# A change to a kernel

A Trainium2 kernel in Tile for eight cores. Each change is traced through the code before it is run; then its result is given, and at the end why.

## The inputs

From the reference program:

~~~python
D_MODEL = 2048
BATCH = 1
SEQ = 256
DEPTH = 2
HEAD_DIM = 128
N_A = DEPTH // 2
N_B = DEPTH - N_A
N_HEADS_A = 12
N_KV_A = 2
HPG_A = N_HEADS_A // N_KV_A
CMP_LEN = 32
CMP_STRIDE = 16
CMP_HIDDEN = 256
SLC_BLK = 64
N_SEL = 16
WIN_A = 512
Q_BLK_A = 64
DIL_CONFIGS = ((128, 1), (512, 4), (2048, 16))
N_DIL_GROUPS = len(DIL_CONFIGS)
DIL_HEADS = 4
N_KV_B = DIL_HEADS
Q_BLK_B = 128
N_MEM = 256
N_MEM_HEADS = 4
D_FF = -(-(8 * D_MODEL) // (3 * 256)) * 256
ROPE_THETA = 10000.0
EPS = 1e-6
NEG_INF = -1e30
TINY = 1e-30
A_Q = N_HEADS_A * HEAD_DIM
A_KV = 6 * N_KV_A * HEAD_DIM
A_GATE = 3 * N_HEADS_A
MEM_Q = N_MEM_HEADS * HEAD_DIM
A_IN = A_Q + A_KV + A_GATE + MEM_Q
A_OUT_IN = A_Q + MEM_Q
B_Q = N_DIL_GROUPS * DIL_HEADS * HEAD_DIM
B_IN = B_Q + MEM_Q
B_OUT_IN = DIL_HEADS * HEAD_DIM + MEM_Q
kernel_name = "yoco_nsa_dilated_mem_swiglu"
~~~

The reference program's inputs, by name, type and shape, before any split over the cores:

~~~text
x: bfloat16 [1, 256, 2048]
mem: bfloat16 [1, 256, 2048]
a_norm_attn: bfloat16 [1, 2048]
a_w_in: bfloat16 [1, 2048, 3620]
a_gate_bias: bfloat16 [1, 36]
a_cmp_pe_k: bfloat16 [1, 32, 128]
a_cmp_w1_k: bfloat16 [1, 4096, 256]
a_cmp_w2_k: bfloat16 [1, 256, 128]
a_cmp_pe_v: bfloat16 [1, 32, 128]
a_cmp_w1_v: bfloat16 [1, 4096, 256]
a_cmp_w2_v: bfloat16 [1, 256, 128]
a_norm_mem: bfloat16 [1, 2048]
a_w_mem_kv: bfloat16 [1, 2048, 1024]
a_w_out: bfloat16 [1, 2048, 2048]
a_norm_ffn: bfloat16 [1, 2048]
a_w_gate: bfloat16 [1, 2048, 5632]
a_w_up: bfloat16 [1, 2048, 5632]
a_w_down: bfloat16 [1, 5632, 2048]
kv_norm: bfloat16 [2048]
w_kv_shared: bfloat16 [2048, 1024]
b_norm_attn: bfloat16 [1, 2048]
b_w_in: bfloat16 [1, 2048, 2048]
b_norm_mem: bfloat16 [1, 2048]
b_w_mem_kv: bfloat16 [1, 2048, 1024]
b_w_out: bfloat16 [1, 1024, 2048]
b_norm_ffn: bfloat16 [1, 2048]
b_w_gate: bfloat16 [1, 2048, 5632]
b_w_up: bfloat16 [1, 2048, 5632]
b_w_down: bfloat16 [1, 5632, 2048]
final_norm: bfloat16 [2048]
~~~

## The kernel

This version passes the check below. Parts that the changes do not touch are left out, as marked.

~~~python
import numpy as np
import ml_dtypes
import concourse.bass as bass
from concourse import mybir
S8 = ("core_a", "core_b", "hbm")
BF = mybir.dt.bfloat16
H = mybir.dt.float16
HS = 1.0 / 16
F32 = mybir.dt.float32
ACT = mybir.ActivationFunctionType
OP = mybir.AluOpType
X = mybir.AxisListType.X
G8 = [list(range(8))]
D = 2048
KT = 16
T = 128
FF = 704
EPS = 1e-6
# ... lines 19 to 82 left out
def kernel(tc, ins, outs):
    nc = tc.nc
    out = outs[0]
    V, A, P, PE = nc.vector, nc.scalar, nc.gpsimd, nc.tensor
# ... lines 87 to 94 left out
    with tc.sbuf_pool(name="sb", bufs=1) as sb, tc.sbuf_pool(name="wk", bufs=2) as wk, \
# ... lines 96 to 98 left out
        def ld(o, i):
            return nc.sync.dma_start(out=o, in_=i)
        def lds(o, i):
            return nc.scalar.dma_start(out=o, in_=i)
        def ldw(o, i, depth=3):
            d = nc.sync.dma_start(out=o, in_=i)
            if len(chain) >= depth:
                tc.add_manual_dep(d.ins, chain[-depth].ins.name, SY, reason="paced load")
            chain.append(d)
            return d
        def bank(name, dt=F32):
            return ps.tile([128, 512 if dt == F32 else 1024], dt, name=name, tag="b", bufs=8)
        xin = [wk.tile([128, D], BF, name=f"xin{h}", tag="xin") for h in range(2)]
        ident = sb.tile([128, 128], BF, name="ident")
        gsrc0 = sb.tile([16, 128], BF, name="gsrc0")
        gsrc = sb.tile([86, 128], BF, name="gsrc")
        cs = sb.tile([128, 2, 256], F32, name="cs")
        fl = sb.tile([128, 6], F32, name="fl")
# ... lines 117 to 129 left out
        ld(wkt[:], win[:, :, bass.ds(ok_, 128)])
        wv = sb.tile([128, KT, 64], BF, name="wv")
        ov = sp * 64 + (sp // 4) * 256 + 2304
        ld(wv[:], win[:, :, bass.ds(ov, 64)])
        ld(fl[:], fl_d[bass.ds(sp, 1)].rearrange("a p f -> p (a f)"))
        ld(cs[:].rearrange("p a t -> p (a t)"), cs_d[:, :])
# ... lines 136 to 147 stand in the diff
        for i, n in enumerate("kv"):
            ld(w1[:, i], ins[f"a_cmp_w1_{n}"][0].rearrange("(l p) c -> p l c", p=128))
        wg = sb.tile([128, KT, 36], BF, name="wg")
        ld(wg[:], win[:, :, 3072:3108])
        gb = sb.tile([1, 36], BF, name="gb")
        ld(gb[:], ins["a_gate_bias"][:, :])
        hm = sb.tile([96, 6], F32, name="hm")
        ld(hm[:], hm_d[:, :])
        masks = sb.tile([128, MEND], BF, name="masks")
        ld(masks[:, 0:MB0], mk_d[bass.ds(sp, 1)].rearrange("a p f -> p (a f)")[:, 0:MB0])
        for i, n in enumerate("kv"):
# ... lines 159 to 169 stand in the diff
        def load_wout(l):
            kt = 16 if l == "a" else 8
            t = sb.tile([128, kt, 256], BF, name=f"wout{l}", tag="wq")
            src = ins[f"{l}_w_out"][0].rearrange("(k p) c -> p k c", p=128)
            for k in range(0, kt, 4):
                ldw(t[:, k:k + 4], src[:, k:k + 4])
# ... lines 176 to 185 left out
            wdt = sb.tile([128, 6, D], BF, name=f"wdown{l}", tag="wdown")
# ... lines 187 to 196 left out
        identh = sb.tile([128, 128], H, name="identh")
# ... lines 198 to 202 left out
        mhalf = sb.tile([128, 1], F32, name="mhalf")
        V.memset(mhalf[:], -0.5)
        onesf = sb.tile([128, 128], F32, name="onesf")
# ... lines 206 to 208 left out
        ones8 = onesf[0:8, :]
        def warm(n):
            p = bank("warm")
            for _ in range(n):
                PE.matmul(p[:, 0:512], lhsT=ident[:], rhs=ident[:].unsqueeze(1).to_broadcast([128, 4, 128]), start=True, stop=True)
        qpadb = [sb.tile([128, 16, 32], H, name=f"qpadb{h}") for h in range(2)]
# ... lines 215 to 224 stand in the diff
            PE.transpose(tp[:, 0:86], gsrc[:], ident[0:86, 0:86])
            V.tensor_copy(gains[:], tp[:, 0:86])
        _, g_mem, g_kv, g_b, g_memb = (gains[:, 16 * i:16 * i + 16] for i in range(5))
        g_ffa, g_ffb, g_fin = (gains[:, 80 + 2 * i:82 + 2 * i] for i in range(3))
        def rope_base(i, h):
            t = wk.tile([128, 2, 128], F32, name="rt", tag="rt", bufs=4)
            tok = slice(128 * h, 128 * h + 128)
            P.tensor_scalar(out=t[:, 0], in0=cs[:, 0, tok], scalar1=fl[:, 2 * i:2 * i + 1], scalar2=fl[:, 2 * i + 1:2 * i + 2],
                            op0=OP.mult, op1=OP.add)
            P.tensor_scalar(out=t[:, 1], in0=cs[:, 1, tok], scalar1=fl[:, 2 * i:2 * i + 1], scalar2=None, op0=OP.mult)
            return t
# ... lines 236 to 258 stand in the diff
                for k in range(8):
# ... lines 260 to 272 stand in the diff
            rxc[h] = rc_
        def prep_r(h):
            rb_ = wk.tile([128, 128], F32, name=f"rxb{h}", tag=f"r{h}", bufs=1)
            bcast_col(rxc[h][:], rb_[:])
            rxb[h] = rb_
        def blend(pst, n, dst):
            tb = wk.tile([128, 256], H, name="blt", tag="blt", bufs=1)
            A.activation(out=tb[:, 0:n * 128], in_=pst, func=ACT.Copy)
# ... lines 281 to 289 stand in the diff
        def mem_norm(h):
# ... lines 291 to 301 stand in the diff
                    PE.transpose(tpx[:, k], sh[:, 128 * (8 * j + k):128 * (8 * j + k) + 128], identh[:])
                A.activation(out=memT[:, 8 * j:8 * j + 8, tok], in_=tpx[:], func=ACT.Copy)
        def mem_kv(l, dst):
            p = bank("mkv")
            for k in range(KT):
                PE.matmul(p[:, 0:256], lhsT=wmem[l][:, k].bitcast(H), rhs=memT[:, k], start=(k == 0), stop=(k == KT - 1))
            blend(p[:, 0:256], 2, dst)
        def rope(pst, n, tab):
            a = wk.tile([128, 2, 128], F32, name="ra", tag="ra")
            b = wk.tile([128, 2, 128], F32, name="rb", tag="rb", bufs=1)
            p3 = pst.rearrange("p (i t) -> p i t", i=n)
            co, si = (tab[:, j].unsqueeze(1).to_broadcast([128, n, 128]) for j in range(2))
            V.tensor_tensor(out=b[0:64, 0:n], in0=p3[64:128], in1=si[64:128], op=OP.mult)
            V.tensor_tensor(out=b[64:128, 0:n], in0=p3[0:64], in1=si[0:64], op=OP.mult)
            V.tensor_tensor(out=a[:, 0:n], in0=p3, in1=co, op=OP.mult)
            return a, b
# ... lines 318 to 332 stand in the diff
            hsrc = hT[h]
            hb = wk.tile([128, 2, T], H, name="hb", tag="hb", bufs=1)
            sqt = wk.tile([128, 2, T], BF, name="sqt", tag="sqt", bufs=1)
            if gain is None:
                V.tensor_scalar(out=hb[:], in0=hsrc[:], scalar1=HS, scalar2=None, op0=OP.mult)
# ... lines 338 to 341 left out
            bcast(cc, sems[0], b[key, h][:], hb[:], repeat="R p f t -> S p R f t")
# ... lines 343 to 345 left out
            s1 = wk.tile([1, T], F32, name="s1", tag="s1", bufs=1)
            A.activation(out=s1[:], in_=p[0:1, 0:T], func=ACT.Copy)
            bcast(cc, sems[1], b[sskey, h][:], s1[:], repeat="R p f -> S (R p) f")
        def out_proj(h, o, w, nh):
            p = bank("op")
            for f in range(2):
                for k in range(nh):
# ... lines 353 to 368 stand in the diff
            th = wk.tile([128, 2, T], F32, name="th", tag="th", bufs=1)
            def mulr(o, i, sl, n, dst, f32):
                rb = r[sl].unsqueeze(1).to_broadcast([sl.stop - sl.start, n, 128])
                if f32:
                    V.tensor_tensor(out=o[dst], in0=i, in1=rb, op=OP.mult)
                else:
                    V.scalar_tensor_tensor(out=o[dst], in0=i, scalar=0.5 * HS, in1=rb, op0=OP.mult, op1=OP.mult)
            al = slice(0, 128)
            if pr == 0:
                mulr(gr, G[:, 0:2], al, 2, al, True)
                A.activation(out=th[:], in_=gr[:], func=ACT.Tanh, scale=0.5)
                mulr(ur, U[hi, 0:2], hi, 2, lo, False)
                mulr(ur, U[lo, 1:3], lo, 2, hi, False)
            elif pr == 1:
                mulr(gr, G[:, 2:4], al, 2, al, True)
                A.activation(out=th[:], in_=gr[:], func=ACT.Tanh, scale=0.5)
                mulr(ur, U[hi, 2:4], hi, 2, lo, False)
                mulr(ur[:, 0:1], U[lo, 3:4], lo, 1, hi, False)
                mulr(ur[:, 1:2], W[lo, 0:1], lo, 1, hi, False)
            else:
                V.tensor_scalar(out=gr[hi, 1], in0=r[hi], scalar1=0.0, scalar2=None, op0=OP.mult)
                mulr(gr[:, 0:1], W[:, 2:3], al, 1, al, True)
                mulr(gr[:, 1:2], U[lo, 0:1], lo, 1, lo, True)
                A.activation(out=th[:], in_=gr[:], func=ACT.Tanh, scale=0.5)
                V.tensor_scalar(out=ur[hi, 1], in0=r[hi], scalar1=0.0, scalar2=None, op0=OP.mult)
                mulr(ur, W[hi, 0:2], hi, 2, lo, False)
# ... lines 395 to 401 stand in the diff
            for s4 in range(2):
                p = bank("dn")
                for ks in (range(5), (5,)):
# ... lines 405 to 415 left out
            bcast(cc, sem, b["dn", h, f][:], part[:], rearrange="R p S t -> S p R t")
# ... lines 417 to 422 left out
        def mem_attn(qpads, kvm, osend, nh0):
            sc = bank("scm")
            for m in range(4):
                for i, qp in enumerate(qpads):
                    PE.matmul(sc[32 * m:32 * m + 32, 0:256], lhsT=qp[:, m], rhs=kvm[:, m, :], start=(i == 0), stop=(i == len(qpads) - 1))
            yield
            st = wk.tile([128, 4], F32, name="stm", tag="stm")
            V.reduce_max(out=st[:, 0:1], in_=sc[:, 0:256], axis=X)
            V.tensor_scalar(out=st[:, 1:2], in0=st[:, 0:1], scalar1=-SCALE, scalar2=None, op0=OP.mult)
            pm = wk.tile([128, 256], H, name="pmm", tag="pmm")
# ... lines 433 to 445 stand in the diff
                for kt in range(2):
                    PE.matmul(po[:, 16 * m:16 * m + 16], lhsT=kvm[:, 4 + m, 128 * kt:128 * kt + 128],
                              rhs=pts[:, kt, 32 * m:32 * m + 16], start=(kt == 0), stop=(kt == 1))
            yield
            V.tensor_copy(osend[:, nh0:nh0 + 4, :].rearrange("p a b -> p (a b)"), po[:, 0:64])
        ba = {}
        for h in range(2):
            ba["q", h] = xtile("a", "q", h, [128, 8, 4, 16])
            ba["kv", h] = xtile("a", "kv", h, [128, 8, 2, 128])
            ba["v", h] = xtile("a", "v", h, [128, 8, 64])
            ba["o", h] = xtile("a", "o", h, [128, 8, 16, 16])
            ba["hg", h] = xtile("a", "hg", h, [128, 8, 2, T])
# ... lines 458 to 463 stand in the diff
        gates = []
        with tc.collective(replica_groups=G8, shared_outs=[t[:] for t in ba.values()], sems=15) as cc:
            sem = iter(cc.sems)
# ... lines 467 to 474 left out
            def kv_proj(h):
                tok = slice(128 * h, 128 * h + 128)
                p = bank("kvp")
                for i, xx in enumerate((xT, xlo)):
                    for k in range(KT):
                        PE.matmul(p[:, 0:128], lhsT=wkt[:, k], rhs=xx[:, k, tok], start=(k == 0 and i == 0), stop=(k == KT - 1 and i == 1))
                for k in range(KT):
                    PE.matmul(p[:, 128:192], lhsT=xT[:, k, tok], rhs=wv[:, k], start=(k == 0), stop=(k == KT - 1))
                r_tabs(h)
                kvs = wk.tile([128, 2, 128], H, name="kvs", tag="kvs")
                vs = wk.tile([128, 64], H, name="vs", tag="vs")
                a, b = rope(p[:, 0:128], 1, rta[h][0])
                V.tensor_tensor(out=a[:, 0], in0=a[:, 0], in1=b[:, 0], op=OP.add)
                A.activation(out=kvs[:, 0], in_=a[:, 0], func=ACT.Copy)
                A.activation(out=vs[:], in_=p[:, 128:192], func=ACT.Copy, scale=rxc[h][:])
                V.tensor_tensor(out=kvs[:, 1], in0=a[:, 0], in1=kvs[:, 0], op=OP.subtract)
                bcast(cc, next(sem), ba["kv", h][:], kvs[:], repeat="R p w f -> S p R w f")
                bcast(cc, next(sem), ba["v", h][:], vs[:], repeat="R p f -> S p R f")
            def q_proj(h):
                tok = slice(128 * h, 128 * h + 128)
                p = bank("qp")
                for i in range(2):
                    for j, xx in enumerate((xT, xlo)):
                        for k in range(KT):
                            PE.matmul(p[:, 128 * i:128 * i + 128], lhsT=wq[:, k, 128 * i:128 * i + 128], rhs=xx[:, k, tok], start=(k == 0 and j == 0), stop=(k == KT - 1 and j == 1))
                qs = wk.tile([128, 8, 2, 2, 16], H, name="qs", tag="qs")
                a, b = rope(p[:, 0:256], 2, rta[h][1])
                V.tensor_tensor(out=a[:], in0=a[:], in1=b[:], op=OP.add)
                a4 = a[:].rearrange("p i (s t) -> p i s t", s=8)
                qv = qs[:].rearrange("p s w i t -> p w i s t")
                A.activation(out=qv[:, 0], in_=a4, func=ACT.Copy)
                V.tensor_tensor(out=qv[:, 1], in0=a4, in1=qv[:, 0], op=OP.subtract)
                bcast(cc, next(sem), ba["q", h][:], qs[:].rearrange("p s w i t -> p s (w i) t"), rearrange="R p S i t -> S p R i t")
# ... lines 508 to 528 left out
            def comp_hid(h):
# ... lines 530 to 545 left out
                hs = wk.tile([128, 64], H, name="hs", tag="hs", bufs=1)
                if nb == 7:
                    V.memset(hs[:], 0.0)
                V.tensor_copy(hs[:].rearrange("p (a n) -> p a n", a=4)[:, :, 0:n2], p[:, 0:64].rearrange("p (a n) -> p a n", a=4)[:, :, 0:n2])
                bcast(cc, next(sem), ba["hid", h][:], hs[:], repeat="R p f -> S p R f")
            def attn_a(h):
# ... lines 552 to 559 stand in the diff
                nb, b0 = (7, 0) if h == 0 else (8, 7)
                nblk = NB0 if h == 0 else NB
                kvt = [ba["kv", i] for i in range(nk)]
                moff = (MA0, MA1)[h]
                coff = (MC0, MC1)[h]
                ql = [[qc[:, w, 6 * g:6 * g + 6].rearrange("p h t -> p (h t)") for w in range(2)] for g in range(2)]
                scs = []
                for g in range(2):
                    sc = bank("sca")
                    PE.matmul(sc[0:96, 0:2 * n], lhsT=ident[0:96, 0:96], rhs=masks[0:96, moff:moff + n].unsqueeze(1).to_broadcast([96, 2, n]), start=True, stop=False)
                    for br in range(2):
                        for kt in range(nk):
                            o = br * n + kt * 128
# ... lines 573 to 590 stand in the diff
                                           in1=hr[:].rearrange("p (a n) -> p a n", a=4)[:, :, g * nb:g * nb + nb], op0=OP.add, op1=OP.mult)
                p = bank("cps")
                for g in range(2):
                    for ht in range(2):
# ... lines 595 to 602 stand in the diff
                    o = 16 * g
                    PE.matmul(sc2[0:96, o:o + nblk], lhsT=ident[0:96, 0:96], rhs=masks[0:96, coff:coff + nblk], start=True, stop=False)
# ... lines 605 to 622 stand in the diff
                V.tensor_scalar(out=sca, in0=sca, scalar1=1.0, scalar2=None, op0=OP.min)
                dgs, pts = [], []
                pt2 = bank("ptc")
# ... lines 626 to 643 stand in the diff
                for g in range(2):
                    og = po[:, 96 * g:96 * g + 96]
                    for br in range(2):
                        for kt in range(nk):
                            i = br * nk + kt
# ... lines 649 to 672 stand in the diff
            bcast(cc, next(sem), ba["mem"][:], mss[0][:], repeat="R p f -> S p R f")
            for h in range(2):
                gate(h)
            fold(wmem[1], g_memb)
            mem_kv(1, mss[1][:])
            wdna = load_dn("a")
            ld(masks[:, MB0:], mk_d[bass.ds(sp, 1)].rearrange("a p f -> p (a f)")[:, MB0:])
            winb = sb.tile([128, KT, 256], BF, name="winb", tag="xT")
# ... lines 681 to 688 stand in the diff
        woutb = load_wout("b")
        bb = {}
        for h in range(2):
            for f in range(2):
                bb["dn", h, f] = xtile("a", f"dn{f}", h, [128, 8, T])
            bb["h2", h] = xtile("a", "h2", h, [128, 8, 2, T])
            bb["ss2", h] = xtile("a", "ss2", h, [8, T], F32)
            bb["q", h] = xtile("b", "q", h, [128, 8, 2, 16])
            bb["kv", h] = xtile("b", "kv", h, [128, 8, 128])
            bb["o", h] = xtile("b", "o", h, [128, 8, 8, 16])
        bb["mem"] = sb.tile([128, 8, 256], H, name="mem_allb", tag="mem_all")
        with tc.collective(replica_groups=G8, shared_outs=[t[:] for t in bb.values()], sems=15) as cc:
# ... lines 701 to 726 stand in the diff
            def attn_b(h):
                qa = bb["q", h]
                nk = h + 1
                n = 128 * nk
                moff = (MB0, MB1)[h]
                os_ = sb.tile([128, 8, 16], H, name=f"osendb{h}")
# ... lines 733 to 735 left out
                st = wk.tile([128, 16], F32, name="stb", tag="stb")
                for g in range(3):
                    sc = bank("scb")
                    PE.matmul(sc[:, 0:n], lhsT=ident[:], rhs=masks[:, moff + g * n:moff + g * n + n], start=True, stop=False)
                    for hh in range(4):
                        for kt in range(nk):
                            PE.matmul(sc[32 * hh:32 * hh + 32, 128 * kt:128 * kt + 128], lhsT=qpadb[h][:, 4 * g + hh], rhs=kvt[kt][:, hh, :],
                                      start=False, stop=(kt == nk - 1))
# ... lines 744 to 749 stand in the diff
                V.tensor_scalar(out=st[:, 4:5], in0=st[:, 3:4], scalar1=-1e20, scalar2=-SCALE, op0=OP.max, op1=OP.mult)
                pr = wk.tile([128, 3, 256], H, name="prb", tag="xin")
# ... lines 752 to 788 stand in the diff
            fold(wkvb, g_kv)
# ... lines 790 to 801 stand in the diff
            bc["ss", h] = xtile("b", "ss", h, [8, T], F32)
            for f in range(2):
                bc["dn", h, f] = xtile("b", f"dn{f}", h, [128, 8, T])
            bc["h2", h] = xtile("b", "h2", h, [128, 8, 2, T])
            bc["ss2", h] = xtile("b", "ss2", h, [8, T], F32)
        with tc.collective(replica_groups=G8, shared_outs=[t[:] for t in bc.values()], sems=12) as cc:
            sem = iter(cc.sems)
            for h in range(2):
                out_proj(h, bb["o", h], woutb, 8)
                send_h(cc, bc, [next(sem), next(sem)], h, g_ffb, "hg", "ss")
            ffn_pair(cc, bc, bc, wgub, wdnb, sem, g_fin, True)
            def final(h):
                p = bank("str")
                PE.matmul(p[:, 0:1], lhsT=bc["ss2", h][:], rhs=ones8[:, 0:1], start=True, stop=True)
                rc = wk.tile([128, 2], F32, name="rc", tag="rc")
# ... lines 817 to 819 left out
                for j in range(2):
                    tpx = bank("tpf", H).rearrange("p (k t) -> p k t", k=8)
# ... lines 822 to 833 left out
            send_h(cc, bc, [next(sem), next(sem)], 1, g_fin, "h2", "ss2")
            final(1)
~~~

## The check

Each version is built for the chip and then run in the instruction-level simulator with its race detector on. The run must end, and the outputs must be finite and agree with the reference within bounds. A version can fail by a data race, a semaphore race, a deadlock, NaN or inf, wrong values, a read of memory that it has not written, or a refusal by the build. The simulator fills memory that was never written with NaN and refuses most reads of bytes that still belong to an earlier tile. Tile gives a tile its slot at its first write; tiles of one tag take their slots in the order in which the code first writes them, while other ready work may be reordered; a deadlock over slots is found when the kernel is built.

## Change 1, to the kernel above

~~~diff
--- before.py
+++ after.py
@@ -136,12 +136,16 @@
         wq = sb.tile([128, KT, 256], BF, name="wq")
         oq = sp * 256 + ((sp + 2) // 8) * 1572
         ld(wq[:], win[:, :, bass.ds(oq, 256)])
+        early = sb.tile([128, 6 * D], H, name="early", tag="wdown")
+        memin = [early[:, 8192 + 2048 * h:10240 + 2048 * h].bitcast(BF) for h in range(2)]
+        for h in range(2):
+            ld(memin[h], ins["mem"][0, 128 * h:128 * h + 128, :])
         pes = sb.tile([8, 128], BF, name="pes")
         ld(pes[0:4, :], ins["a_cmp_pe_k"][0])
         ld(pes[4:8, :], ins["a_cmp_pe_v"][0])
         for i in range(4):
             ld_gain(i)
-        xo = wk.tile([128, 2, 256], BF, name="xo", tag="pr")
+        xo = wk.tile([128, 2, 256], BF, name="xo", tag="qc")
         ld(xo[:], ins["x"][0, :, bass.ds(sp * 256, 256)].rearrange("(t p) c -> p t c", p=128))
         w1 = sb.tile([128, 2, 4, 256], BF, name="w1")
         w2 = sb.tile([128, 2, 2, 128], BF, name="w2")
@@ -159,11 +163,6 @@
             ld(w2[:, i], ins[f"a_cmp_w2_{n}"][0].rearrange("(t p) c -> p t c", p=128))
         for i in range(4, 8):
             ld_gain(i)
-        memin = []
-        for h in range(2):
-            t = wk.tile([128, D], BF, name=f"memin{h}", tag="xin")
-            ldw(t[:], ins["mem"][0, 128 * h:128 * h + 128, :])
-            memin.append(t)
         wmem = [sb.tile([128, KT, 128], BF, name="wmema", tag="wmem"), sb.tile([128, KT, 128], BF, name="wmemb", tag="wkt")]
         def load_wmem(l):
             ldw(wmem[l][:], ins["ab"[l] + "_w_mem_kv"][0].rearrange("(k p) c -> p k c", p=128))
@@ -215,10 +214,11 @@
         for h in range(2):
             P.memset(qpadb[h][:], 0.0)
         qpad = [t[:, 0:8].rearrange("p (w m) t -> p w m t", w=2) for t in qpadb]
-        tp = bank("tpg", BF)
-        PE.transpose(tp[:, 0:16], gsrc0[:], ident[0:16, 0:16])
         g_at = sb.tile([128, 16], F32, name="g_at")
-        V.tensor_copy(g_at[:], tp[:, 0:16])
+        def g_at_rows():
+            tp = bank("tpg", BF)
+            PE.transpose(tp[:, 0:16], gsrc0[:], ident[0:16, 0:16])
+            V.tensor_copy(g_at[:], tp[:, 0:16])
         gains = sb.tile([128, 86], F32, name="gains")
         def gain_rows():
             tp = bank("tpg", BF)
@@ -236,23 +236,23 @@
         def rope_scale(t, rb):
             V.tensor_tensor(out=t[:], in0=t[:], in1=rb.unsqueeze(1).to_broadcast([128, 2, 128]), op=OP.mult)
         def bcast_col(col, dst):
-            dgf = wk.tile([128, 128], F32, name="dgf", tag="dgf", bufs=1)
+            dgf = wk.tile([128, 128], F32, name="dgf", tag="rb", bufs=1)
             V.tensor_scalar(out=dgf[:], in0=ident[:], scalar1=col, scalar2=None, op0=OP.mult)
             p = bank("rbp")
             PE.matmul(p[:, 0:128], lhsT=onesf[:], rhs=dgf[:], start=True, stop=True)
             V.tensor_copy(dst, p[:, 0:128])
         xT = sb.tile([128, KT, 256], H, name="xT", tag="xT")
-        early = sb.tile([128, 6 * D], H, name="early", tag="wdown")
         xlo = early[:, 0:4096].rearrange("p (k t) -> p k t", k=KT)
         memT = early[:, 4096:8192].rearrange("p (k t) -> p k t", k=KT)
-        ctile = early[:, 8192:10240].bitcast(F32).rearrange("p (a t) -> p a t", a=4)
+        ctile = sb.tile([128, 4, 256], F32, name="ctile", tag="h2_all0")
         hT = [sb.tile([128, 2, T], F32, name=f"hT{h}") for h in range(2)]
         rxb, rxc = {}, {}
         def prep_x(h):
             tok = slice(128 * h, 128 * h + 128)
             ss = wk.tile([128, 4], F32, name="ssx")
-            def sq():
-                A.activation(out=memT[:, :, tok], in_=xin[h][:].rearrange("p (k t) -> p k t", k=KT), func=ACT.Square, accum_out=ss[:, 0:1])
+            if h == 0:
+                V.scalar_tensor_tensor(out=memT[:, :, tok], in0=xin[h][:].rearrange("p (k t) -> p k t", k=KT), scalar=1.0,
+                                       in1=xin[h][:].rearrange("p (k t) -> p k t", k=KT), op0=OP.mult, op1=OP.mult, accum_out=ss[:, 0:1])
             banks = []
             for j in range(2):
                 tpx = bank("tpx", BF).rearrange("p (k t) -> p k t", k=8)
@@ -260,13 +260,13 @@
                     PE.transpose(tpx[:, k], xin[h][:, 128 * (8 * j + k):128 * (8 * j + k) + 128], ident[:])
                 banks.append(tpx)
             if h == 0:
-                sq()
+                g_at_rows()
             for k in range(KT):
                 A.activation(out=xT[:, k, tok], in_=banks[k // 8][:, k % 8], func=ACT.Copy, scale=g_at[:, k:k + 1])
             for k in range(KT):
                 V.scalar_tensor_tensor(out=xlo[:, k, tok], in0=banks[k // 8][:, k % 8], scalar=g_at[:, k:k + 1], in1=xT[:, k, tok], op0=OP.mult, op1=OP.subtract)
             if h == 1:
-                sq()
+                A.activation(out=memT[:, :, tok], in_=xin[h][:].rearrange("p (k t) -> p k t", k=KT), func=ACT.Square, accum_out=ss[:, 0:1])
             rc_ = sb.tile([128, 1], F32, name=f"rxc{h}")
             V.tensor_scalar(out=ss[:, 1:2], in0=ss[:, 0:1], scalar1=1.0 / D, scalar2=EPS, op0=OP.mult, op1=OP.add)
             P.tensor_tensor(out=rc_[:], in0=ss[:, 1:2], in1=mhalf[:], op=OP.pow)
@@ -281,9 +281,8 @@
             tq = bank("tpb", H)
             for i in range(n):
                 PE.transpose(tq[:, 128 * i:128 * i + 128], tb[:, 128 * i:128 * i + 128], identh[:])
-            vv = wk.tile([128, 256], H, name="blv", tag="blv", bufs=1)
-            V.tensor_scalar(out=vv[:, 0:n * 128], in0=tq[:, 0:n * 128], scalar1=fl[:, 5:6], scalar2=None, op0=OP.mult)
-            V.scalar_tensor_tensor(out=dst, in0=tb[:, 0:n * 128], scalar=fl[:, 4:5], in1=vv[:, 0:n * 128], op0=OP.mult, op1=OP.add)
+            V.tensor_scalar(out=dst, in0=tq[:, 0:n * 128], scalar1=fl[:, 5:6], scalar2=None, op0=OP.mult)
+            V.scalar_tensor_tensor(out=dst, in0=tb[:, 0:n * 128], scalar=fl[:, 4:5], in1=dst, op0=OP.mult, op1=OP.add)
         def fold(t, g):
             for k in range(KT):
                 V.tensor_scalar(out=t[:, k].bitcast(H), in0=t[:, k], scalar1=g[:, k:k + 1], scalar2=None, op0=OP.mult)
@@ -291,11 +290,11 @@
             tok = slice(128 * h, 128 * h + 128)
             src = memin[h]
             ss = wk.tile([128, 2], F32, name="ss")
-            A.activation(out=memT[:, :, tok], in_=src[:].rearrange("p (k t) -> p k t", k=KT), func=ACT.Square, accum_out=ss[:, 0:1])
+            A.activation(out=memT[:, :, tok], in_=src.rearrange("p (k t) -> p k t", k=KT), func=ACT.Square, accum_out=ss[:, 0:1])
             V.tensor_scalar(out=ss[:, 1:2], in0=ss[:, 0:1], scalar1=1.0 / D, scalar2=EPS, op0=OP.mult, op1=OP.add)
             P.tensor_tensor(out=ss[:, 1:2], in0=ss[:, 1:2], in1=mhalf[:], op=OP.pow)
-            sh = src[:].bitcast(H)
-            V.tensor_scalar(out=sh, in0=src[:], scalar1=ss[:, 1:2], scalar2=None, op0=OP.mult)
+            sh = src.bitcast(H)
+            V.tensor_scalar(out=sh, in0=src, scalar1=ss[:, 1:2], scalar2=None, op0=OP.mult)
             for j in range(2):
                 tpx = bank("tph", H).rearrange("p (k t) -> p k t", k=8)
                 for k in range(8):
@@ -318,15 +317,22 @@
         def bcast(cc, sem, o, i, **kw):
             inc = cc.remote_dma_broadcast_einops(o, i, remote_sem=sem, **kw)
             cc.wait_inc(sem, inc, acquire=[o])
-        def stat_r(ssall, name):
-            p = bank("str")
-            PE.matmul(p[:, 0:1], lhsT=ssall[:], rhs=ones8[:, 0:1], start=True, stop=True)
-            rc = wk.tile([128, 2], F32, name="rcs", tag="rc")
-            V.tensor_scalar(out=rc[:, 0:1], in0=p[:, 0:1], scalar1=HS * HS / D, scalar2=HS * HS * EPS, op0=OP.mult, op1=OP.add)
-            P.tensor_tensor(out=rc[:, 1:2], in0=rc[:, 0:1], in1=mhalf[:], op=OP.pow)
-            r = wk.tile([128, 128], F32, name=name, tag="r" + name[-1], bufs=1)
-            bcast_col(rc[:, 1:2], r[:])
-            return r
+        class Stat:
+            def __init__(self, ssall, name):
+                self.ss, self.name = ssall, name
+            def a(self):
+                p = bank("str")
+                PE.matmul(p[:, 0:1], lhsT=self.ss[:], rhs=ones8[:, 0:1], start=True, stop=True)
+                rc = wk.tile([128, 2], F32, name="rcs", tag="rc")
+                V.tensor_scalar(out=rc[:, 0:1], in0=p[:, 0:1], scalar1=HS * HS / D, scalar2=HS * HS * EPS, op0=OP.mult, op1=OP.add)
+                P.tensor_tensor(out=rc[:, 1:2], in0=rc[:, 0:1], in1=mhalf[:], op=OP.pow)
+                self.dgf = wk.tile([128, 128], F32, name="dgf", tag="rb", bufs=1)
+                V.tensor_scalar(out=self.dgf[:], in0=ident[:], scalar1=rc[:, 1:2], scalar2=None, op0=OP.mult)
+            def b(self):
+                self.r = wk.tile([128, 128], F32, name=self.name, tag="r" + self.name[-1], bufs=1)
+                p = bank("rbp")
+                PE.matmul(p[:, 0:128], lhsT=onesf[:], rhs=self.dgf[:], start=True, stop=True)
+                V.tensor_copy(self.r[:], p[:, 0:128])
         def xtile(l, n, h, shape, dt=H):
             return sb.tile(shape, dt, name=f"{n}_all{l}{h}", tag=f"{n}_all{h}")
         def send_h(cc, b, sems, h, gain, key, sskey):
@@ -353,16 +359,19 @@
                     PE.matmul(p[:, 128 * f:128 * f + 128], lhsT=w[:, k, 128 * f:128 * f + 128], rhs=o[:, :, k, :], start=(k == 0), stop=(k == nh - 1))
             V.tensor_tensor(out=hT[h][:], in0=hT[h][:], in1=p[:, 0:256].rearrange("p (f t) -> p f t", f=2), op=OP.add)
         acts = {}
-        def gu_part(h, pr, w, rhs, r):
+        def gu_part(h, pr, w, rhs, stat):
             if pr == 0:
                 acts[h] = (wk.tile([128, 6, T], H, name="act", tag="act"), bank("guU"), bank("guG"), bank("guW"))
             act, U, G, W = (acts[h][0], *(t[:].rearrange("p (i t) -> p i t", i=4) for t in acts[h][1:]))
             slot = {5: U[:, 0], 6: U[:, 1], 7: U[:, 2], 8: U[:, 3], 0: G[:, 0], 1: G[:, 1], 2: G[:, 2], 3: G[:, 3], 9: W[:, 0], 10: W[:, 1], 4: W[:, 2]}
             for mt in ((5, 0, 6, 1, 7), (2, 8, 3, 9), (4, 10))[pr]:
+                if pr == 0 and mt == 0:
+                    stat.a()
+                if pr == 0 and mt == 7:
+                    stat.b()
                 for k in range(KT):
                     PE.matmul(slot[mt], lhsT=w[:, k, 128 * mt:128 * mt + 128], rhs=rhs[:, k // 2, k % 2], start=(k == 0), stop=(k == KT - 1))
-            if callable(r):
-                r = r()
+            r = stat.r
             lo, hi = slice(0, 64), slice(64, 128)
             gr = wk.tile([128, 2, T], F32, name="gr", tag="gr", bufs=2)
             ur = wk.tile([128, 2, T], H, name="ur", tag="ur", bufs=1)
@@ -395,7 +404,6 @@
                 mulr(ur[:, 0:1], W[lo, 1:2], lo, 1, hi, False)
             V.scalar_tensor_tensor(out=gr[:], in0=th[:], scalar=1.0, in1=gr[:], op0=OP.add, op1=OP.mult)
             V.tensor_tensor(out=act[:, 2 * pr:2 * pr + 2], in0=gr[:], in1=ur[:], op=OP.mult)
-            return r
         def dn_part(cc, b, sem, h, f, wdt):
             act = acts[h][0]
             part = wk.tile([128, 8, T], H, name="part", tag="xin")
@@ -433,13 +441,13 @@
             A.activation(out=pm[:], in_=sc[:, 0:256], func=ACT.Exp, scale=SCALE, bias=st[:, 1:2], accum_out=st[:, 2:3])
             yield
             V.reciprocal(out=st[:, 3:4], in_=st[:, 2:3])
-            dg = wk.tile([128, 128], H, name="dgm", tag="dgm")
-            V.tensor_scalar(out=dg[:], in0=ident[:], scalar1=st[:, 3:4], scalar2=None, op0=OP.mult)
+            dg = wk.tile([128, 128], H, name="dgm", tag="dgm", bufs=3)
+            V.tensor_scalar(out=dg[:], in0=identh[:], scalar1=st[:, 3:4], scalar2=None, op0=OP.mult)
             pt = bank("ptm")
             for kt in range(2):
                 PE.matmul(pt[:, 128 * kt:128 * kt + 128], lhsT=pm[:, 128 * kt:128 * kt + 128], rhs=dg[:], start=True, stop=True)
             yield
-            pts = wk.tile([128, 2, 128], H, name="ptsm", tag="ptsm")
+            pts = wk.tile([128, 2, 128], H, name="ptsm", tag="ptsm", bufs=3)
             A.activation(out=pts[:].rearrange("p a b -> p (a b)"), in_=pt[:, 0:256], func=ACT.Copy)
             po = bank("pom")
             for m in range(4):
@@ -458,6 +466,9 @@
             ba["ss", h] = xtile("a", "ss", h, [8, T], F32)
             ba["hid", h] = xtile("a", "hid", h, [128, 8, 64])
         ba["mem"] = sb.tile([128, 8, 256], H, name="mem_alla", tag="mem_all")
+        def run(g):
+            for _ in g:
+                pass
         hsil = sb.tile([128, 2, 2, 2, NB], H, name="hsil")
         pe = sb.tile([128, 8], F32, name="pe")
         mss = [sb.tile([128, 256], H, name=f"ms{l}") for l in range(2)]
@@ -552,8 +563,8 @@
                 qa = ba["q", h]
                 nk = h + 1
                 n = 128 * nk
-                os_ = sb.tile([128, 16, 16], H, name=f"osend{h}")
-                qc = wk.tile([128, 2, 16, 16], H, name="qc", tag="qc", bufs=1)
+                os_ = osa[h]
+                qc = wk.tile([128, 2, 16, 16], H, name="qc", tag="qc")
                 for w in range(2):
                     V.tensor_copy(qc[:, w].rearrange("p (r i) t -> p r (i t)", i=2), qa[:, :, 2 * w:2 * w + 2].rearrange("p r i t -> p r (i t)"))
                     V.tensor_copy(qpad[h][:, w, :, 0:16], qc[:, w, 12:16])
@@ -573,18 +584,16 @@
                             for a_, b_ in ((0, 0), (0, 1), (1, 0)):
                                 PE.matmul(sc[0:96, o:o + 128], lhsT=ql[g][a_], rhs=kvt[kt][:, 4 + 2 * br + g, b_], start=False, stop=(br == 1 and kt == nk - 1 and a_ == 1))
                     scs.append(sc)
-                ma = mem_attn([qpad[h][:, 0], qpad[h][:, 1]], ba["mem"], os_, 12)
-                next(ma)
+                yield
                 st = wk.tile([96, 24], F32, name="sta", tag="sta")
                 mx = st[:, 0:6].rearrange("p (g b) -> p g b", g=2)
                 ng, den, sca = st[:, 6:12], st[:, 12:18], st[:, 18:24]
                 for g in range(2):
                     V.reduce_max(out=mx[:, g, 1:3], in_=scs[g][0:96, 0:2 * n].rearrange("p (a n) -> p a n", a=2), axis=X)
-                hr = wk.tile([128, 64], F32, name="hr", tag="hr", bufs=1)
+                hr = wk.tile([128, 64], F32, name="hr", tag="hr")
                 V.reduce_sum(out=hr[:], in_=ba["hid", h][:].rearrange("p r f -> p f r"), axis=X)
                 th = wk.tile([128, 64], F32, name="thc", tag="thc", bufs=1)
                 A.activation(out=th[:], in_=hr[:], func=ACT.Tanh, scale=0.5)
-                next(ma)
                 for g in range(2):
                     V.scalar_tensor_tensor(out=hsil[:].rearrange("p a t g b -> p (a t) g b")[:, :, g, b0:b0 + nb],
                                            in0=th[:].rearrange("p (a n) -> p a n", a=4)[:, :, g * nb:g * nb + nb], scalar=1.0,
@@ -595,8 +604,8 @@
                         PE.matmul(p[:, 16 * g:16 * g + nblk], lhsT=w2[:, 0, ht], rhs=hsil[:, 0, ht, g, 0:nblk], start=(ht == 0), stop=(ht == 1))
                     for ht in range(2):
                         PE.matmul(p[0:nblk, 64 + 128 * g:192 + 128 * g], lhsT=hsil[:, 1, ht, g, 0:nblk], rhs=w2[:, 1, ht], start=(ht == 0), stop=(ht == 1))
-                kc = wk.tile([128, 2, 16], H, name="kc", tag="kc", bufs=1)
-                vc = wk.tile([16, 256], H, name="vc", tag="vc", bufs=1)
+                kc = wk.tile([128, 2, 16], H, name="kc", tag="kc")
+                vc = wk.tile([16, 256], H, name="vc", tag="vc")
                 V.tensor_scalar(out=kc[:, :, 0:nblk], in0=p[:, 0:32].rearrange("p (g b) -> p g b", g=2)[:, :, 0:nblk], scalar1=0.5, scalar2=None, op0=OP.mult)
                 sc2 = bank("sc2")
                 for g in range(2):
@@ -605,18 +614,19 @@
                     for w in range(2):
                         PE.matmul(sc2[0:96, o:o + nblk], lhsT=ql[g][w], rhs=kc[:, g, 0:nblk], start=False, stop=(w == 1))
                 V.tensor_scalar(out=vc[0:nblk, :], in0=p[0:nblk, 64:320], scalar1=0.5, scalar2=None, op0=OP.mult)
-                next(ma)
+                yield
                 V.reduce_max(out=mx[:, :, 0], in_=sc2[0:96, 0:32].rearrange("p (g b) -> p g b", g=2)[:, :, 0:nblk], axis=X)
                 V.tensor_scalar(out=ng, in0=st[:, 0:6], scalar1=-1e20, scalar2=-SCALE, op0=OP.max, op1=OP.mult)
                 prs = []
+                prt = wk.tile([96, 2, 2, 256], H, name="pr", tag="xin")
                 pc = wk.tile([96, 2, 16], H, name="pc", tag="pc")
                 for g in range(2):
-                    pr = wk.tile([96, 2, 256], H, name="pr", tag="pr")
+                    pr = prt[:, g]
                     for br in range(2):
                         A.activation(out=pr[:, br, 0:n], in_=scs[g][0:96, br * n:br * n + n], func=ACT.Exp, scale=SCALE, bias=ng[:, 3 * g + 1 + br:3 * g + 2 + br], accum_out=den[:, 3 * g + 1 + br:3 * g + 2 + br])
                     A.activation(out=pc[:, g, 0:nblk], in_=sc2[0:96, 16 * g:16 * g + nblk], func=ACT.Exp, scale=SCALE, bias=ng[:, 3 * g:3 * g + 1], accum_out=den[:, 3 * g:3 * g + 1])
                     prs.append(pr)
-                next(ma)
+                yield
                 V.tensor_scalar(out=den, in0=den, scalar1=TINY, scalar2=None, op0=OP.max)
                 V.reciprocal(out=sca, in_=den)
                 V.tensor_tensor(out=sca, in0=sca, in1=gates[h][:].rearrange("p g b -> p (g b)"), op=OP.mult)
@@ -626,18 +636,17 @@
                 for g in range(2):
                     dg = wk.tile([96, 3, 96], H, name="dg", tag="dg")
                     for br in (1, 2, 0):
-                        V.tensor_scalar(out=dg[:, br], in0=ident[0:96, 0:96], scalar1=sca[:, 3 * g + br:3 * g + br + 1], scalar2=None, op0=OP.mult)
+                        V.tensor_scalar(out=dg[:, br], in0=identh[0:96, 0:96], scalar1=sca[:, 3 * g + br:3 * g + br + 1], scalar2=None, op0=OP.mult)
                     pt = bank("pta")
                     for br in range(2):
                         for kt in range(nk):
                             i = br * nk + kt
                             PE.matmul(pt[:, 96 * i:96 * i + 96], lhsT=prs[g][:, br, 128 * kt:128 * kt + 128], rhs=dg[:, 1 + br], start=True, stop=True)
                     PE.matmul(pt2[0:nblk, 96 * g:96 * g + 96], lhsT=pc[:, g, 0:nblk], rhs=dg[:, 0], start=True, stop=True)
-                    pq = wk.tile([128, 4, 96], H, name="pts", tag="pts")
+                    pq = wk.tile([128, 4, 96], H, name="pts", tag="pts", bufs=3)
                     A.activation(out=pq[:, 0:2 * nk].rearrange("p a b -> p (a b)"), in_=pt[:, 0:192 * nk], func=ACT.Copy)
                     pts.append(pq)
-                for _ in ma:
-                    pass
+                yield
                 pcs = wk.tile([16, 192], H, name="pcs", tag="pcs", bufs=1)
                 V.tensor_copy(pcs[0:nblk], pt2[0:nblk, 0:192])
                 po = bank("poa")
@@ -649,24 +658,22 @@
                             r0 = 2 * g + 4 * br
                             PE.matmul(og, lhsT=ba["v", kt][:, r0:r0 + 2].rearrange("p r f -> p (r f)"), rhs=pts[g][:, i], start=(i == 0), stop=False)
                     PE.matmul(og, lhsT=vc[0:nblk, 128 * g:128 * g + 128], rhs=pcs[0:nblk, 96 * g:96 * g + 96], start=False, stop=True)
+                yield
                 V.tensor_copy(os_[:, 0:12, :].rearrange("p a b -> p (a b)"), po[:, 0:192])
-                bcast(cc, next(sem), ba["o", h][:], os_[:], repeat="R p n t -> S p R n t")
-            for h in range(2):
-                kv_proj(h)
-            for h in range(2):
-                q_proj(h)
+            osa = [sb.tile([128, 16, 16], H, name=f"osend{h}") for h in range(2)]
+            def attn_a_mem(h):
+                yield from mem_attn([qpad[h][:, 0], qpad[h][:, 1]], ba["mem"], osa[h], 12)
+            kv_proj(0)
+            kv_proj(1)
             gain_rows()
             tp = bank("tpp", BF)
             PE.transpose(tp[:, 0:8], pes[:], ident[0:8, 0:8])
             V.tensor_copy(pe[:], tp[:, 0:8])
-            for h in range(2):
-                tpx = bank("tpx", BF).rearrange("p (k t) -> p k t", k=8)
-                for f in range(2):
-                    PE.transpose(tpx[:, f], xo[:, h, 128 * f:128 * f + 128], ident[:])
-                V.tensor_copy(hT[h][:], tpx[:, 0:2])
+            q_proj(0)
+            mem_norm(0)
+            mem_norm(1)
+            q_proj(1)
             comp_hid(0)
-            for h in range(2):
-                mem_norm(h)
             comp_hid(1)
             fold(wmem[0], g_mem)
             mem_kv(0, mss[0][:])
@@ -681,8 +688,31 @@
             ldw(winb[:], ins["b_w_in"][0].rearrange("(k p) c -> p k c", p=128))
             wkvb = sb.tile([128, KT, 128], BF, name="wkvb", tag="wkt")
             ldw(wkvb[:], ins["w_kv_shared"].rearrange("(k p) c -> p k c", p=128))
-            attn_a(0)
-            attn_a(1)
+            a0, a1, m0, m1 = attn_a(0), attn_a(1), attn_a_mem(0), attn_a_mem(1)
+            next(a0)
+            next(a1)
+            next(a0)
+            next(a0)
+            next(a1)
+            next(m0)
+            next(a1)
+            next(m0)
+            next(a0)
+            next(m1)
+            next(a1)
+            next(m1)
+            next(m0)
+            next(a0)
+            run(a0)
+            next(m0)
+            run(m0)
+            bcast(cc, next(sem), ba["o", 0][:], osa[0][:], repeat="R p n t -> S p R n t")
+            next(m1)
+            next(a1)
+            run(a1)
+            next(m1)
+            run(m1)
+            bcast(cc, next(sem), ba["o", 1][:], osa[1][:], repeat="R p n t -> S p R n t")
             for h in range(2):
                 out_proj(h, ba["o", h], wouta, 16)
                 send_h(cc, ba, [next(sem), next(sem)], h, g_ffa, "hg", "ss")
@@ -701,26 +731,31 @@
             sem = iter(cc.sems)
             bcast(cc, next(sem), bb["mem"][:], mss[1][:], repeat="R p f -> S p R f")
             rtb = [(rope_base(2, h), rope_base(0, h)) for h in range(2)]
-            def kvq_b(h, r):
-                tk, tq = rtb[h]
+            pk, pq, sB = {}, {}, [Stat(bb["ss2", h], f"rB{h}") for h in range(2)]
+            def mm_k(h):
                 hin = bb["h2", h]
-                p = bank("kvb")
+                pk[h] = bank("kvb")
                 for k in range(KT):
-                    PE.matmul(p[:, 0:128], lhsT=wkvb[:, k].bitcast(H), rhs=hin[:, k // 2, k % 2], start=(k == 0), stop=(k == KT - 1))
-                p2 = bank("qb")
+                    PE.matmul(pk[h][:, 0:128], lhsT=wkvb[:, k].bitcast(H), rhs=hin[:, k // 2, k % 2], start=(k == 0), stop=(k == KT - 1))
+            def mm_q(h):
+                hin = bb["h2", h]
+                pq[h] = bank("qb")
                 for i in range(2):
                     for k in range(KT):
-                        PE.matmul(p2[:, 128 * i:128 * i + 128], lhsT=winb[:, k, 128 * i:128 * i + 128].bitcast(H), rhs=hin[:, k // 2, k % 2], start=(k == 0), stop=(k == KT - 1))
-                rr = r()
-                rope_scale(tk, rr[:])
-                a, b = rope(p[:, 0:128], 1, tk)
+                        PE.matmul(pq[h][:, 128 * i:128 * i + 128], lhsT=winb[:, k, 128 * i:128 * i + 128].bitcast(H), rhs=hin[:, k // 2, k % 2], start=(k == 0), stop=(k == KT - 1))
+            def ev_k(h):
+                tk = rtb[h][0]
+                rope_scale(tk, sB[h].r[:])
+                a, b = rope(pk[h][:, 0:128], 1, tk)
                 V.tensor_tensor(out=a[:, 0], in0=a[:, 0], in1=b[:, 0], op=OP.add)
                 kvs = wk.tile([128, 128], H, name="kvsb", tag="kvs")
                 blend(a[:, 0], 1, kvs[:])
                 bcast(cc, next(sem), bb["kv", h][:], kvs[:], repeat="R p f -> S p R f")
-                rope_scale(tq, rr[:])
+            def ev_q(h):
+                tq = rtb[h][1]
+                rope_scale(tq, sB[h].r[:])
                 qs = wk.tile([128, 8, 2, 16], H, name="qs", tag="qs")
-                a, b = rope(p2[:, 0:256], 2, tq)
+                a, b = rope(pq[h][:, 0:256], 2, tq)
                 V.tensor_tensor(out=qs[:].rearrange("p s i t -> p i s t"), in0=a[:].rearrange("p i (s t) -> p i s t", s=8),
                                 in1=b[:].rearrange("p i (s t) -> p i s t", s=8), op=OP.add)
                 bcast(cc, next(sem), bb["q", h][:], qs[:], rearrange="R p S i t -> S p R i t")
@@ -744,6 +779,7 @@
                     scs.append(sc)
                 ma = mem_attn([qpadb[h][:, 12:16]], bb["mem"], os_, 4)
                 next(ma)
+                yield
                 for g in range(3):
                     V.reduce_max(out=st[:, g:g + 1], in_=scs[g][:, 0:n], axis=X)
                 V.reduce_max(out=st[:, 3:4], in_=st[:, 0:3], axis=X)
@@ -752,37 +788,40 @@
                 for g in range(3):
                     A.activation(out=pr[:, g, 0:n], in_=scs[g][:, 0:n], func=ACT.Exp, scale=SCALE, bias=st[:, 4:5], accum_out=st[:, 5 + g:6 + g])
                 next(ma)
+                yield
                 V.reduce_sum(out=st[:, 8:9], in_=st[:, 5:8], axis=X)
                 V.reciprocal(out=st[:, 9:10], in_=st[:, 8:9])
-                dg = wk.tile([128, 128], H, name="dgm", tag="dgm")
-                V.tensor_scalar(out=dg[:], in0=ident[:], scalar1=st[:, 9:10], scalar2=None, op0=OP.mult)
+                dg = wk.tile([128, 128], H, name="dgm", tag="dgm", bufs=3)
+                V.tensor_scalar(out=dg[:], in0=identh[:], scalar1=st[:, 9:10], scalar2=None, op0=OP.mult)
                 pt = bank("ptd")
                 for kt in range(nk):
                     for g in range(3):
                         PE.matmul(pt[:, 128 * kt:128 * kt + 128], lhsT=pr[:, g, 128 * kt:128 * kt + 128], rhs=dg[:], start=(g == 0), stop=(g == 2))
                 next(ma)
-                pts = wk.tile([128, 2, 128], H, name="ptsm", tag="ptsm")
+                yield
+                pts = wk.tile([128, 2, 128], H, name="ptsm", tag="ptsm", bufs=3)
                 A.activation(out=pts[:].rearrange("p a b -> p (a b)")[:, 0:n], in_=pt[:, 0:n], func=ACT.Copy)
                 next(ma)
                 po = bank("pod")
                 for hh in range(4):
                     for kt in range(nk):
                         PE.matmul(po[:, 16 * hh:16 * hh + 16], lhsT=kvt[kt][:, 4 + hh, :], rhs=pts[:, kt, 32 * hh:32 * hh + 16], start=(kt == 0), stop=(kt == nk - 1))
+                yield
                 for _ in ma:
                     pass
                 V.tensor_copy(os_[:, 0:4, :].rearrange("p a b -> p (a b)"), po[:, 0:64])
                 bcast(cc, next(sem), bb["o", h][:], os_[:], repeat="R p n t -> S p R n t")
             def ffn_pair(cc, b, hgb, w_gu, w_dn, sem, gain, last):
-                r0 = gu_part(0, 0, w_gu, hgb["hg", 0], lambda: stat_r(hgb["ss", 0], "rA0"))
-                gu_part(0, 1, w_gu, hgb["hg", 0], r0)
-                gu_part(0, 2, w_gu, hgb["hg", 0], r0)
-                r1 = gu_part(1, 0, w_gu, hgb["hg", 1], lambda: stat_r(hgb["ss", 1], "rA1"))
+                s0, s1 = (Stat(hgb["ss", h], f"rA{h}") for h in range(2))
+                for pr in range(3):
+                    gu_part(0, pr, w_gu, hgb["hg", 0], s0)
+                gu_part(1, 0, w_gu, hgb["hg", 1], s1)
                 dn_part(cc, b, next(sem), 0, 0, w_dn)
                 dn_part(cc, b, next(sem), 0, 1, w_dn)
-                gu_part(1, 1, w_gu, hgb["hg", 1], r1)
-                gu_part(1, 2, w_gu, hgb["hg", 1], r1)
+                gu_part(1, 1, w_gu, hgb["hg", 1], s1)
                 dn_fin(b, 0)
                 send_h(cc, b, [next(sem), next(sem)], 0, gain, "h2", "ss2")
+                gu_part(1, 2, w_gu, hgb["hg", 1], s1)
                 dn_part(cc, b, next(sem), 1, 0, w_dn)
                 dn_part(cc, b, next(sem), 1, 1, w_dn)
             ffn_pair(cc, bb, ba, wgua, wdna, sem, None, False)
@@ -790,12 +829,30 @@
             fold(winb, g_b)
             wgub = load_gu("b")
             wdnb = load_dn("b")
-            kvq_b(0, lambda: stat_r(bb["ss2", 0], "rB0"))
+            sB[0].a()
+            mm_k(0)
+            sB[0].b()
+            mm_q(0)
             dn_fin(bb, 1)
             send_h(cc, bb, [next(sem), next(sem)], 1, None, "h2", "ss2")
-            kvq_b(1, lambda: stat_r(bb["ss2", 1], "rB1"))
-            attn_b(0)
-            attn_b(1)
+            ev_k(0)
+            ev_q(0)
+            mm_k(1)
+            sB[1].a()
+            mm_q(1)
+            sB[1].b()
+            ev_k(1)
+            ev_q(1)
+            a0, a1 = attn_b(0), attn_b(1)
+            next(a0)
+            next(a0)
+            next(a1)
+            next(a0)
+            next(a1)
+            next(a0)
+            next(a1)
+            run(a0)
+            run(a1)
         bc = {}
         for h in range(2):
             bc["hg", h] = xtile("b", "hg", h, [128, 8, 2, T])
~~~

### Trace

1. The hunks in order.
   - Load block: `early` (tag "wdown") moves up. `memin` becomes two views of it, loaded with `ld`. `xo` goes from tag "pr" to tag "qc".
   - The `memin` tiles of tag "xin" go.
   - `g_at` is filled by the new `g_at_rows()`.
   - `dgf` takes tag "rb", and `ctile` takes tag "h2_all0". The squares of `prep_x` for h=0 move to `V`.
   - `blend` drops `vv` and works in `dst`. `mem_norm` uses views.
   - `stat_r` becomes class `Stat` with `a` and `b`, and `gu_part` calls them between matmul groups.
   - `mem_attn`: `identh`, and bufs=3 on "dgm" and "ptsm".
   - `run` is added. `attn_a` becomes a generator with `osa`, and `pr` becomes part of `prt` (tag "xin").
   - Projection block: reordered, and the loop that transposes `xo` is removed.
   - Attention calls are interleaved through `next`.
   - `kvq_b` splits into `mm_k`, `mm_q`, `ev_k` and `ev_q`. `attn_b` becomes a generator, and `ffn_pair` is reordered.

2. `early` has 6*2048 = 12288 elements of 2 bytes. View h=0 is 8192 to 10240 and h=1 is 10240 to 12288, so both are in bounds. `xlo` holds 0 to 4096 and `memT` 4096 to 8192, so nothing overlaps them. The old `ctile` sat at 8192 to 10240. Its new tile is 4*256*4 = 4096 bytes under "h2_all0", whose other tiles are 8*2*128*2 = 4096 bytes. The next one, `bb["h2", 0]`, is written in the second collective, after the compression that uses `ctile`. The sizes agree.

3. Do the new memory views reach `mem_norm` under their names? `ld(memin[h], ...)` writes both, then `mem_norm` reads `src = memin[h]` and writes `sh = src.bitcast(H)` over the same bytes elementwise. The copy into `wdown` by `load_dn("a")` comes after `mem_kv(1, ...)`. Writers precede readers.

4. `g_at` is read by `A.activation(... scale=g_at[:, k:k + 1])`. For h=0, `g_at_rows()` stands before that loop, and h=1 follows. The order of the printed lines inside `prep_x` covers it, if h=0 is called first; the call itself is left out.

5. Tag "rb" has one slot, shared by `dgf` and `b` of `rope`. Can `Stat.a` hold it while another "rb" tile is first written before `Stat.b` releases it? In `gu_part` pr=0 the order is mt 5, `a`, 0, 6, 1, `b`, 7, with only matmuls between. In the b layer it is `sB[0].a()`, `mm_k(0)`, `sB[0].b()`, then `sB[1].a()`, `mm_q(1)`, `sB[1].b()`. No `rope` falls inside any window, so there is no slot cycle.

6. Tags "r0" and "r1" have one slot each. `rA1` is last read in `gu_part(1, 2, ...)`, which now comes before the last `dn_part` calls. `rB1` is first written in `sB[1].b()` much later. Likewise `rA0` ends at pr=2 for h=0, before `rB0`. These hold.

7. `blend`: the first op writes `dst` from PSUM `tq`; the second reads `tb` and `dst`, both SBUF, and writes `dst` at matching indices. One PSUM input at most, and Tile orders the pair. Legal.

8. `attn_a` banks, tag "b", 8 slots, counted here in turn by first write. a0 takes slots 1, 2 for `sca`, and a1 takes 3, 4. a0 takes 5, 6 (`cps`, `sc2`), and its third part runs the `Exp` reads that free 1, 2. a1 takes 7, 8. m0's `scm` is the ninth and comes round to 1, whose readers are already written. a1's `Exp` then frees 3, 4 before a0's `pta`, `ptc`, `pta` come to 2, 3, 4. m1's `scm` takes 5; a1's next three take 6, 7, 8, with `sc2` of a1 already read. m0's `ptm` takes 1, read out by m0's exp. `poa` of a0 takes 2, after the `A.activation` into `pq` has read `pta`. In the same count the last four (`pom`, `ptm`, `poa`, `pom`) take 3, 4, 5, 6, each with its readers earlier in the code. No cycle.

9. Yield counts: a0 receives `next` five times, then `run`; m0 four, then `run`. `attn_a` has 5 yields and `mem_attn` 4, so none stops early. Each `bcast` of `osa[h]` follows both `run` calls. `prt` for a0 and a1 uses the two "xin" slots (2048 bytes in 4096), and `part` comes later. For `attn_b`, eight banks are taken by a0 and a1 (3 `scb` + 1 `scm` each); a0's `Exp` reads precede its `ptd`. Those close.

10. The projection block. Removed are
   `PE.transpose(tpx[:, f], xo[:, h, 128 * f:128 * f + 128], ident[:])` and `V.tensor_copy(hT[h][:], tpx[:, 0:2])`.
   Does an added line write `hT` in their place? The added lines there are the `osa` list, `attn_a_mem`, `kv_proj`, `q_proj` and `mem_norm` calls. No other added line names `xo` except its tile, and none writes `hT`. The hunk header claims 24 old lines and 22 new ones; counting gives 24 and 22, so no line is missing from it.

11. Who then writes `hT` first? It is created by `hT = [sb.tile([128, 2, T], F32, name=f"hT{h}") ...]`. The first printed use is in `out_proj`: `V.tensor_tensor(out=hT[h][:], in0=hT[h][:], in1=p[...], op=OP.add)`, called as `out_proj(0, ba["o", 0], wouta, 16)` in the first collective. It reads all 128 x 2 x 128 fp32 values as `in0`. `send_h` only reads `hT`, and `dn_fin` comes later. The lines left out are unchanged, and a write there ahead of the removed copy would have been overwritten by it in the passing version. Nothing printed fills the residual, and `xo` is loaded but never read.

12. Consequence: the first `out_proj` reads bytes of its own untagged tile that no instruction has written, which the simulator holds as NaN. That NaN would pass into `send_h`, the statistics and every output. The read comes first.

13. Weighing: slots, banks, views and generator counts close. The lost initialisation of `hT` is certain on every schedule and is met at `out_proj(0, ...)`. The forecast is failure by a read of never-written memory, with NaN as its follow-on form.

Verdict before the run: it reads memory that it has not written, or goes out of bounds (chance of passing: 4 in 100).

### Result

The version read memory that it had not written, or went out of bounds.

~~~text
concourse.bass_interp.WorkerFailure: Worker process crashed during simulation: 1 (exit code 1), 3 (exit code 1), 4 (exit code 1), 5 (exit code 1), 6 (exit code 1), 8 (exit code 1)
Worker 1 raised RuntimeError: Attempt to read data for sbuf tensor hT0_204 (id: 41) accessed memory that's uninitialized
(The other workers' errors are in this exception's `raised`, and on stderr.)
~~~

## Trying a fix

Steps 10 to 12 already found this fault. Worker 1's message names `hT0_204` (id: 41), which is `hT[0]`, the residual that `out_proj(0, ...)` reads as `in0`. The repair restores the removed transposes of `xo` and the copy into each `hT[h]`, ahead of attention, which reuses tag "qc".

~~~diff
--- before.py
+++ after.py
@@ -670,4 +670,9 @@
             PE.transpose(tp[:, 0:8], pes[:], ident[0:8, 0:8])
             V.tensor_copy(pe[:], tp[:, 0:8])
+            for h in range(2):
+                tpx = bank("tpx", BF).rearrange("p (k t) -> p k t", k=8)
+                for f in range(2):
+                    PE.transpose(tpx[:, f], xo[:, h, 128 * f:128 * f + 128], ident[:])
+                V.tensor_copy(hT[h][:], tpx[:, 0:2])
             q_proj(0)
             mem_norm(0)
~~~

Both `hT` tiles are filled whole before `out_proj` adds to them. The two extra banks are read out at once by their copies, so the bank order stays closed. `xo` and `qc` are both 1024 bytes, and `xo` is read before either `qc` is written. No space or semaphore is added. The remaining risk is a fault in the reordered later phases that the first one hid, such as a race or a wrong value. Chance of passing: 84 in 100.

The patched version passed the check.

The run confirms that the `hT` tiles are now written before `out_proj` adds to them, and that the reordered phases pass with this loop. It was not run on a chip. The patch cures the fault and takes back only the removal of the loop. By the code, the loop could also stand after `q_proj(1)`, still ahead of attention; that place was not run. The message names the tile but no instruction, so `out_proj(0, ...)` as its reader is inferred from the code.

## Why change 1 failed

A version can fail by a read of memory that it has not written; the rule is stated under "The check" and the run enforced it. In the passing kernel the loop over `xo` protected the in-place add of `out_proj`: it filled both `hT` tiles in the projection block, and Tile ordered that write before the add.

A chip would be harmed too, by the code: the add would use whatever bytes lay there instead of x. Not run on a chip.

The trace in hindsight. The forecast was right. Steps 10 and 11 decided it: the removed copy was listed, and `out_proj` was followed as the first printed use of `hT`.

Step 2 on `ctile`, step 4 on the call order of `prep_x`, and step 11 on `dn_fin` and `send_h` leaned on left-out lines. Step 11 did not rule out a left-out write after the removed loop; the message settles that for the first of the two tiles. The NaN spread of steps 12 and 13 was not run, as the read itself was refused.

The yield counts, 5 in `attn_a` and 4 in `mem_attn`, recount correctly, and no run found a slot cycle among the banks. The later attention code passed in the patched version.

To carry over. When a change reorders a block of calls and removes a loop, list every tile that the loop wrote and find another writer ahead of the tile's next read, above all for a residual that is only ever added to. A load whose tile no longer has a reader is a sign of such a loss.
